# A change to a kernel

A Trainium2 kernel in raw Bass. Each change is traced through the code before it is run; then its result is given, and at the end why.

## The inputs

From the reference program:

~~~python
D_MODEL = 1024
BATCH = 1
SEQ = 512
DEPTH = 2
MIX_WIDTH = D_MODEL
GDN_HEADS = 4
GDN_DK = D_MODEL // 8
GDN_DV = D_MODEL // 8
GDN_CONV = 4
GDN_CHUNK = 64
GDN_QK = GDN_HEADS * GDN_DK
GDN_V = GDN_HEADS * GDN_DV
SC_WIDTH = D_MODEL // 4
SC_CONV = 3
DIFF_HEADS = 4
DIFF_DV = D_MODEL // 16
DIFF_DQK = DIFF_DV // 2
DIFF_QK = DIFF_HEADS * 2 * DIFF_DQK
DIFF_V = DIFF_HEADS * DIFF_DV
ATTN_BLOCK = 128
REL_BUCKETS = 32
REL_MAX_DIST = 128
PEER_HEADS = 8
PEER_KEYS = 128
PEER_EXPERTS = PEER_KEYS * PEER_KEYS
PEER_TOPK = 16
PEER_DKEY = D_MODEL // 4
PEER_BLOCK = 128
EPS = 1e-6
IN_SPLITS = (GDN_QK, GDN_QK, GDN_V, GDN_V, GDN_HEADS, GDN_HEADS,
             SC_WIDTH, SC_WIDTH, SC_WIDTH,
             DIFF_QK, DIFF_QK, DIFF_V)
IN_WIDTH = 2 * GDN_QK + 2 * GDN_V + 2 * GDN_HEADS + 3 * SC_WIDTH + 2 * DIFF_QK + DIFF_V
kernel_name = 'hybrid_gdn_shortconv_diffattn_peer'
_drawn_inputs = setup_inputs
def setup_inputs(seed: int = 0) -> dict:
    key = jax.random.key(seed)
    ks = jax.random.split(key, 20)
    f32 = jnp.float32
    def nrm(k, shape, scale):
        return jax.random.normal(k, shape, f32) * scale
    dt = jnp.exp(jax.random.uniform(ks[6], (DEPTH, GDN_HEADS), f32, math.log(1e-3), math.log(1e-1)))
    return {
        'x': nrm(ks[0], (BATCH, SEQ, D_MODEL), 1.0),
        'rel_bias': nrm(ks[1], (REL_BUCKETS, DIFF_HEADS), 0.5),
        'attn_norm': 1.0 + nrm(ks[2], (DEPTH, D_MODEL), 0.02),
        'w_in': nrm(ks[3], (DEPTH, D_MODEL, IN_WIDTH), D_MODEL ** -0.5),
        'gdn_conv': nrm(ks[4], (DEPTH, GDN_CONV, 2 * GDN_QK + GDN_V), GDN_CONV ** -0.5),
        'gdn_a_log': jnp.log(jax.random.uniform(ks[5], (DEPTH, GDN_HEADS), f32, 1.0, 16.0)),
        'gdn_dt_bias': dt + jnp.log(-jnp.expm1(-dt)),
        'gdn_out_norm': 1.0 + nrm(ks[7], (DEPTH, GDN_DV), 0.02),
        'sc_conv': nrm(ks[8], (DEPTH, SC_CONV, SC_WIDTH), SC_CONV ** -0.5),
        'diff_q_norm': 1.0 + nrm(ks[9], (DEPTH, DIFF_DQK), 0.02),
        'diff_k_norm': 1.0 + nrm(ks[10], (DEPTH, DIFF_DQK), 0.02),
        'diff_lambda': nrm(ks[11], (DEPTH, 4, DIFF_DQK), 0.1),
        'diff_subln': 1.0 + nrm(ks[12], (DEPTH, DIFF_DV), 0.02),
        'w_out': nrm(ks[13], (DEPTH, MIX_WIDTH, D_MODEL), MIX_WIDTH ** -0.5),
        'ffn_norm': 1.0 + nrm(ks[14], (DEPTH, D_MODEL), 0.02),
        'peer_wq': nrm(ks[15], (DEPTH, D_MODEL, PEER_HEADS * PEER_DKEY), D_MODEL ** -0.5),
        'peer_keys': nrm(ks[16], (DEPTH, PEER_HEADS, 2, PEER_KEYS, PEER_DKEY // 2), (PEER_DKEY // 2) ** -0.5),
        'peer_u': nrm(ks[17], (DEPTH, PEER_EXPERTS, D_MODEL), D_MODEL ** -0.5),
        'peer_v': nrm(ks[18], (DEPTH, PEER_EXPERTS, D_MODEL), 0.25),
    }
def setup_inputs(seed=0):
    import zlib
    import numpy as np
    out = dict(_drawn_inputs(seed))
    spreads = {}
    factors = {'gdn_out_norm': 3.085, 'diff_q_norm': 3.234, 'diff_k_norm': 3.213, 'diff_subln': 3.407}
    for name, (base, spread) in spreads.items():
        noise = np.random.default_rng([zlib.crc32(name.encode()), seed]).standard_normal(out[name].shape)
        drawn = base * np.exp(spread * noise) if base else spread * noise
        out[name] = jnp.asarray(drawn.astype(out[name].dtype))
    for name, factor in factors.items():
        out[name] = (out[name] * factor).astype(out[name].dtype)
    return out
~~~

## The kernel

This version passes the check below. Parts that the changes do not touch are left out, as marked.

~~~python
import math
from contextlib import ExitStack
import concourse.bass as bass
import numpy as np
from concourse import mybir
P = 128
D = 1024
SEQ = 512
DEPTH = 2
TILES = SEQ // P
PAIRS = DEPTH * TILES
KC = D // P
# ... lines 13 to 16 left out
IN_W = 3592
C_Z, C_B, C_A, C_SC, C_DQ, C_DV = 1536, 2048, 2052, 2056, 2824, 3336
BLK = IN_W // 8
BUCKETS = 32
# ... lines 21 to 32 left out
LEVELS = 7
WSLOTS = 4
# ... lines 35 to 41 stand in the diff
          + [n for h in range(1, 4) for n in (f"lg{h}0", f"lg{h}1", f"aT{h-1}", f"pv{h-1}")] + ["aT3", "pv3", "zT"]
          + ["op0", "op1", "mT0", "mT1"] + [f"wq{i}" for i in range(4)] + [f"qT{i}" for i in range(4)] + [f"sc{i}" for i in range(4)])
PLAN = ([("n0", 2, 0, 3), ("pj0", 2, 0, 1), ("pj1", 0, 2, 0), ("pj2", 0, 2, 0), ("pj3", 0, 2, 0), ("xT", 0, 1, 0), ("pj4", 0, 1, 0), ("pj5", 0, 1, 0), ("pj6", 0, 1, 0),
# ... lines 45 to 49 left out
def sequence(plan):
    out, n = [], {"V": 0, "U": 0}
    for name, v, u, _ in plan:
        for i in range(max(u, v)):
            for kind, k in (("V", v), ("U", u)):
                if i < k:
                    out.append((name, kind, n[kind]))
# ... lines 57 to 59 left out
SEQ_A, SEQ_TAIL = sequence(PLAN), sequence(TAIL)
PE_TAKES = [rows for _, v, _, rows in PLAN for _ in range(v)]
# ... lines 62 to 73 stand in the diff
    AX = mybir.AxisListType.X
    ctx = ExitStack()
    with ctx:
        def sb(name, cols, dt=f32):
            return ctx.enter_context(nc.sbuf_tensor(name, [P, cols], dt))
        def sem(name):
            return ctx.enter_context(nc.semaphore(name))
        hbuf = sb("hbuf", TILES * D)
        ring = sb("ring", SLOTS * UNIT * D)
        preA, preB = ring[:, 0:8 * D], ring[:, 8 * D:16 * D]
        wring = sb("wring", WSLOTS * 2048)
        nT = sb("nT", D)
        n2A = sb("n2A", D)
        n2U = sb("n2U", D)
        proj = sb("proj", IN_W)
        par = sb("par", P_W)
        state = sb("state", GH * P)
        strip = sb("strip", 4 * STRIP)
        keyT = sb("keyT", 2 * SEQ)
        vcache = sb("vcache", TILES * 256)
        ident = sb("ident", P)
        triu = sb("triu", P)
        ones = sb("ones", P)
        lmask = sb("lmask", LEVELS * P)
        iota16 = sb("iota16", TOPK)
        carry = sb("carry", PAIRS)
        hist = sb("hist", 12 * 3)
        shist = sb("shist", 2 * 2)
        diag = sb("diag", 2 * (UNIT - 1) * P)
# ... lines 103 to 108 stand in the diff
        step_names = ["dve_chain", "act_chain", "var_ready", "sd_ready", "par_loaded", "keys_loaded", "h_copied", "ssq_ready",
                      "normed", "conv_in", "conv_done", "silu_done", "gate_arg", "gate_exp", "gate_ln", "g_ready", "gc_ready",
# ... lines 111 to 117 stand in the diff
        step_sems = list(S.values()) + full + free
        row_in = [sem(f"row{r}") for r in range(SLOTS * UNIT)]
        usedU, usedV, usedVd, idx_ready, idxT_ready = sem("usedU"), sem("usedV_pe"), sem("usedV_dve"), sem("idx_ready"), sem("idxT_ready")
        wrow = [sem(f"weights{i}") for i in range(WSLOTS)]
        w_used = sem("w_used")
# ... lines 123 to 127 left out
        pro_chain, met = sem("pro_chain"), sem("steps_met")
        def v3(ap, b, c):
            return ap.rearrange("p (b c) -> p b c", b=b, c=c)
# ... lines 131 to 133 left out
        def layer(j):
            return j // TILES
        def cut(ap, size, i):
            return ap[:, bass.ds(i * size, size)]
        conv_x, conv_y, sT, xs, tapv = ar[:, 0:1572], ar[:, 1572:3108], ar[:, 3108:3876], ar[:, 3876:4136], ar[:, 4136:5672]
        sq, kb, qhT, khT, kbT, qgT = ar[:, 0:1024], ar[:, 1024:1536], ar[:, 1536:2048], ar[:, 2048:2560], ar[:, 2560:3072], ar[:, 3072:3584]
        et, lt, xm, mxa = ar[:, 3584:4096], ar[:, 4096:4608], ar[:, 4608:5120], ar[:, 5120:5632]
        mxb, tm = ar[:, 0:512], ar[:, 512:1024]
# ... lines 142 to 147 stand in the diff
        scores = proj[:, 0:2048]
        topv, topi, topf = proj[:, 2048:2304], proj[:, 2304:2560].bitcast(u32), proj[:, 2560:2816]
        best, pos, posx = proj[:, 2816:2944], proj[:, 2944:3072].bitcast(u32), proj[:, 3072:3200].bitcast(u32)
        posf, e0, e1 = proj[:, 3200:3328], proj[:, 3328:3456], proj[:, 3456:3584]
        ssq, var, sd, rstd = small[:, 0:16], small[:, 16:32], small[:, 32:48], small[:, 48:64]
# ... lines 153 to 161 left out
        vT = peer_v.rearrange("l e d -> (l e) d")
        def wslot(i, n):
# ... lines 164 to 174 stand in the diff
                for pos, (where, kind, n) in enumerate(seq):
                    if where == name and gathered and not (first and kind == "V" and n < SLOTS):
# ... lines 177 to 188 left out
        def _(sp):
            sp.dma_start(hbuf[:].rearrange("p (t d) -> p t d", t=TILES), x[0].rearrange("(t p) d -> p t d", p=P)).then_inc(pro_load, 16)
            sp.dma_start(preB[0:ROWS_OH, 0:GW], bucket_onehot).then_inc(pro_bias, 16)
            sp.dma_start(preB[0:BUCKETS, 1024:1028], rel_bias).then_inc(pro_bias, 16)
            for l in range(DEPTH):
                o = l * P_W
                for dst, src in ((PG, attn_norm[l]), (PG + D, ffn_norm[l]), (P_ON, gdn_out_norm[l]), (P_QG, diff_q_norm[l]),
                                 (P_QG + 32, diff_k_norm[l]), (P_SUB, diff_subln[l]), (P_NA, gdn_a_log[l]), (P_DT, gdn_dt_bias[l]),
                                 (2 * P_W + l * P - o, diff_lambda[l].rearrange("a b -> (a b)"))):
                    n = src.shape[0]
                    sp.dma_start(preA[:, o + dst:o + dst + n], src.partition_broadcast(P)).then_inc(pro_misc, 16)
# ... lines 200 to 209 stand in the diff
                        src, n, half, b = w_out_d, 512, i % 2, (i - 16) // 2
                    else:
                        src, n, half, b = wq_d, 512, i % 2, (i - 20) // 2
# ... lines 213 to 221 stand in the diff
            sp.wait_ge(out_done, 16)
        @block.gpsimd
        def _(pool):
            n = [0]
            def link(ins):
                n[0] += 1
                ins.then_inc(pro_pool, 1)
                pool.wait_ge(pro_pool, n[0])
            link(nc.gpsimd.memset(ident[:], 0.0))
            link(nc.gpsimd.affine_select(out=ident[:], in_=ident[:], compare_op=ALU.not_equal, fill=1.0, base=0, pattern=[[-1, P]], channel_multiplier=1))
# ... lines 232 to 244 left out
            def gather(t, first, seq, pos):
# ... lines 246 to 264 left out
                for r in range(UNIT):
# ... lines 266 to 270 left out
                    else:
                        table, idx = vT, idxU[:, UNIT * unit_of(n) + r:UNIT * unit_of(n) + r + 1]
# ... lines 273 to 278 stand in the diff
            schedule(pool, step)
            for pos in range(SLOTS):
                gather(PAIRS + 1, False, SEQ_TAIL, pos)
        @block.scalar
# ... lines 283 to 299 stand in the diff
            def root(n):
                roots[0] += 1
                act.wait_ge(S["var_ready"], roots[0])
                nc.scalar.activation(sd[:, 0:n], var[:, 0:n], ACT.Sqrt).then_inc(S["sd_ready"], 1)
            def diags(t, first, q):
                if q >= 2 and not (first and q < SLOTS + 2):
                    act.wait_ge(usedV, pe_count(t, q - 1))
                if q == SLOTS:
                    act.wait_ge(S["coef_ready"], 1)
                for r in range(PE_TAKES[q % NU]):
                    d, kk = (UNIT - 1) * (q % 2) + r, UNIT * unit_of(q) + r
                    nc.scalar.activation(diag[:, d * P:(d + 1) * P], ident[:], ACT.Copy, scale=coefV[:, kk:kk + 1]).then_inc(S["diag_ready"], 1)
            def stage_a(j, mix, u):
# ... lines 313 to 326 stand in the diff
                    empty(f"xT{i}", v3(conv_x, 12, 131)[:, 4 * i:4 * i + 4, 3:131], 512, src=lambda w: v3(w[:], 4, P))
                mix("xT")
                proj_out(4)
                act.wait_ge(S["gate_arg"], 1)
                nc.scalar.activation(beta, proj[:, C_B:C_B + 4], ACT.Sigmoid).then_inc(S["gb_sig"], 1)
                nc.scalar.activation(ga1, ga1, ACT.Exp).then_inc(S["gate_exp"], 1)
                proj_out(5)
# ... lines 334 to 339 stand in the diff
                proj_out(7)
                got("sT0", sT[:, 0:512])
                empty("sT1", sT[:, 512:768], 256)
                mix("conv")
                empty("gcum", small[:, 84:92], 8)
# ... lines 345 to 355 left out
                got("qhT", qhT)
                got("khT", khT)
                got("kbT", kbT)
                got("qgT", qgT)
                mix("X0")
                for m in range(1, LEVELS):
                    mix(f"L{m}")
                    if m == 3:
                        root(16)
                    if m == LEVELS - 1:
                        w = filled("dT")
# ... lines 367 to 373 stand in the diff
                got("vn", vnew)
                got("oo", osb)
                mix("sn")
                root(4)
                for h in range(4):
                    o = h * STRIP + 384
                    jj = j % TILES
                    nc.scalar.activation(win[:, 512 * h:512 * h + 512], strip[:, bass.ds(o - 128 * jj, 512)], ACT.Copy).then_inc(S["window_ready"], 1)
                got("yT", nT[:, 0:512])
# ... lines 383 to 385 left out
                for h in range(4):
                    for m in range(2):
                        act.wait_ge(S["lg_ready"], 2 * h + m + 1)
                        o = ((h % 2) * 2 + m) * 512
                        nc.scalar.activation(lgs[:, o:o + 512], lgs[:, o:o + 512], ACT.Exp, bias=lneg[:, 2 * h + m:2 * h + m + 1],
                                             accum_out=lsum[:, 2 * h + m:2 * h + m + 1]).then_inc(S["exp_ready"], 1)
                    if h:
                        mix(f"at{h}")
                        got(f"aT{h-1}", aTs[:, 512 * ((h - 1) % 2):512 * ((h - 1) % 2) + 512])
                        empty(f"pv{h-1}", od[:, 64 * (h - 1):64 * h], 64)
                got("aT3", aTs[:, 512:1024])
                empty("pv3", od[:, 192:256], 64)
                mix("pv3")
                root(4)
                empty("zT", nT[:, 768:1024], 256)
                mix("op0")
# ... lines 402 to 408 stand in the diff
                    got(f"mT{i}", nT[:, 512 * i:512 * i + 512])
                for i in range(4):
                    mix(f"wq{i}")
                    got(f"wq{i}", proj[:, 512 * i:512 * i + 512])
                for i in range(4):
                    got(f"qT{i}", qTp[:, 512 * i:512 * i + 512])
# ... lines 415 to 421 stand in the diff
                act.wait_ge(S["gates_arg"], 1)
                nc.scalar.activation(best, best, ACT.Exp).then_inc(S["gates_exp"], 1)
                mix("r8")
                mix("r9")
            def gelu():
                act.wait_ge(S["dots_done"], 1)
                nc.scalar.activation(hid[:], hid[:], ACT.Gelu).then_inc(S["gelu_ready"], 1)
# ... lines 429 to 434 stand in the diff
            for h in range(4):
                for q in range(2):
                    i = 2 * h + q
                    act.wait_ge(pro_pe, i + 1)
                    nc.scalar.activation(preB[:, 4096 + 512 * i:4096 + 512 * i + 512], work[i % 4][:], ACT.Copy).then_inc(pro_act, 1)
            act.wait_ge(pro_act, 8)
            for h in range(4):
                act.dma_start(strip_scr[h], preB[:, 4096 + h * GW:4096 + (h + 1) * GW]).then_inc(pro_scr, 16)
            for i in range(8):
                act.wait_ge(pro_pe, 9 + i)
                nc.scalar.activation(ar[:, 1024 + 512 * i:1536 + 512 * i], work[i % 4][:], ACT.Copy).then_inc(pro_keyT, 1)
# ... lines 446 to 453 left out
            for l in range(DEPTH):
                act.dma_start(par_scr[l], preA[:, l * P_W:(l + 1) * P_W]).then_inc(pro_scr, 16)
                act.dma_start(keys_scr[l], ar[:, 1024 + 2048 * l:1024 + 2048 * (l + 1)]).then_inc(pro_scr, 16)
            act.wait_ge(pro_scr, 128)
            for h in range(4):
                src = strip_scr[h].rearrange("p n -> (p n)")[127:127 + P * (GW - 1)].rearrange("(p n) -> p n", n=GW - 1)[:, 0:STRIP]
                act.dma_start(strip[:, h * STRIP:(h + 1) * STRIP], src).then_inc(pro_scr, 16)
            act.dma_start(par[:], par_scr[0]).then_inc(pro_scr, 16)
            act.wait_ge(pro_scr, 208)
            act.drain().then_inc(act_end, 1)
# ... lines 464 to 469 stand in the diff
                else:
                    mix("last_n")
                    gelu()
                    mix("last_v")
                finish(t + 1, a)
            schedule(act, step)
            for q in range(SLOTS):
                diags(PAIRS + 1, False, q)
# ... lines 478 to 491 stand in the diff
                for i, s in enumerate(blocks):
                    ins = nc.tensor.transpose(w[:, i * P:(i + 1) * P], s, ident[:])
                filled(name, ins)
            def blocks(ap, n):
                return [ap[:, i * P:(i + 1) * P] for i in range(n)]
            def heads(name, pairs):
                w = fill(name)
                for i, (l, r) in enumerate(pairs):
                    ins = nc.tensor.matmul(w[:, i * P:(i + 1) * P], l, r, start=True, stop=True)
                filled(name, ins)
            def rows_v(t, first, q, pos):
                m = unit_of(q)
                if m == 0 and not first:
                    pe.wait_ge(S["acc_read"], 1)
                for r in range(PE_TAKES[q]):
                    d, s = (UNIT - 1) * (q % 2) + r, UNIT * (pos % SLOTS) + r
                    pe.wait_ge(S["diag_ready"], PE_DONE[q] + r + 1 - (PE_DONE[SLOTS] if first else 0))
                    pe.wait_ge(row_in[s], row_count(t, pos))
                    for c in range(2):
# ... lines 511 to 543 stand in the diff
                pe.wait_ge(S["g_ready"], 1)
                w = fill("gcum")
                nc.tensor.matmul(w[:, 0:4], triu[:], g, start=True, stop=True)
                filled("gcum", nc.tensor.matmul(w[:, 4:8], ones[:], g, start=True, stop=True))
                pe.wait_ge(S["g_ready"], 2)
                heads("grow", [(gbc[:, h * P:(h + 1) * P], triu[:]) for h in range(GH)])
                pe.wait_ge(S["silu_done"], 1)
                for i in range(3):
                    flip(f"cN{i}", blocks(conv_y[:, 512 * i:512 * i + 512], 4))
# ... lines 553 to 591 left out
                for h in range(GH):
                    s = slice(h * P, (h + 1) * P)
                    nc.tensor.matmul(w[:, s], ttm[:, s], vb[:, s], start=True, stop=False)
                    ins = nc.tensor.matmul(w[:, s], nwT[:, s], state[:, s], start=False, stop=True)
# ... lines 596 to 599 left out
                for h in range(GH):
                    s = slice(h * P, (h + 1) * P)
                    nc.tensor.matmul(w[:, s], qgT[:, s], state[:, s], start=True, stop=False)
                    ins = nc.tensor.matmul(w[:, s], et[:, s], vnew[:, s], start=False, stop=True)
# ... lines 604 to 614 left out
                def values(h):
# ... lines 616 to 620 left out
                    for kt in range(TILES):
                        ins = nc.tensor.matmul(w[:, 0:64], aTs[:, 512 * (h % 2) + kt * P:512 * (h % 2) + (kt + 1) * P],
# ... lines 623 to 626 left out
                flip("yT", blocks(osb, 4))
# ... lines 628 to 635 left out
                flip("zT", blocks(od, 2))
                out_of("yT")
# ... lines 638 to 652 stand in the diff
                    flip(f"qT{i}", blocks(proj[:, 512 * i:512 * i + 512], 4))
                out_of("qT3")
                pe.wait_ge(S["keys_loaded"], 16)
                for i in range(4):
                    out_of(f"qT{i}")
# ... lines 658 to 672 left out
            for i in range(8):
# ... lines 674 to 676 left out
                for a in range(4):
                    b = 4 * i + a
                    ins = nc.tensor.transpose(work[i % 4][:, a * P:(a + 1) * P], wring[:, b * P:(b + 1) * P], ident[:])
                ins.then_inc(pro_pe, 1)
            for b in range(12):
                nc.tensor.transpose(work[4][:, b * 8:(b + 1) * 8], preB[0:8, 2048 + b * P:2048 + (b + 1) * P], ident[0:8, 0:8])
            for b in range(2):
                ins = nc.tensor.transpose(work[4][:, 128 + b * 8:134 + b * 8], preA[0:6, 5120 + b * P:5120 + (b + 1) * P], ident[0:6, 0:6])
            ins.then_inc(pro_pe, 1)
            pe.drain().then_inc(pe_end, 1)
# ... lines 687 to 692 stand in the diff
                else:
                    mix("last_n")
                    mix("last_v")
                pe.drain().then_inc(pe_end, 1)
                pe.wait_ge(step_go, t + 2)
                pe.sem_inc(met, 1)
            schedule(pe, step)
            for q in range(SLOTS):
                rows_v(PAIRS + 1, False, q, q)
        @block.vector
        def _(dve):
            count = {}
            V = nc.vector
            def link(ins, signal="dve_chain"):
                if isinstance(signal, str):
                    count[signal] = count.get(signal, 0) + 1
                    signal = (S[signal], count[signal])
# ... lines 710 to 723 stand in the diff
                V.tensor_scalar(var[:, 0:n], ssq[:, 0:n], 1.0 / width, EPS, ALU.mult, ALU.add).then_inc(S["var_ready"], 1)
                roots[0] += 1
                dve.wait_ge(S["sd_ready"], roots[0])
                link(V.reciprocal(rstd[:, 0:n], sd[:, 0:n]))
            def squares(tmp, ap, n, w):
                link(V.tensor_tensor(tmp, ap, ap, ALU.mult))
                link(V.tensor_reduce(ssq[:, 0:n], v3(tmp, n, w), AX, ALU.add))
            def dots(t, m, pos):
                for r in range(UNIT):
# ... lines 733 to 735 left out
                    V.tensor_tensor_reduce(out=rw, in0=rw, in1=n2U[:], scale=1.0, scalar=0.0, op0=ALU.mult, op1=ALU.add,
                                           accum_out=hid[:, kk:kk + 1]).then_inc(usedU, 1)
# ... lines 738 to 747 left out
            def top16(n, w, src, vals, inds, mix, r):
                for part in range(2):
                    o = 8 * part
                    for i in range(n):
                        ins = V.max(out=vals[:, 16 * i + o:16 * i + o + 8], in_=src[:, w * i:w * i + w])
                    link(ins)
                    mix(f"r{r + 3 * part}")
                    for i in range(n):
                        ins = V.max_index(out=inds[:, 16 * i + o:16 * i + o + 8], in_max=vals[:, 16 * i + o:16 * i + o + 8], in_values=src[:, w * i:w * i + w])
                    link(ins)
                    if part == 0:
                        mix(f"r{r + 1}")
                    if part == 0:
                        for i in range(n):
                            ins = V.match_replace(out=src[:, w * i:w * i + w], in_to_replace=vals[:, 16 * i:16 * i + 8],
                                                  in_values=src[:, w * i:w * i + w], imm_value=-3e38)
                        link(ins)
# ... lines 765 to 780 stand in the diff
                        sums_in(j)
                for i in range(3):
                    emptied(f"xT{i}")
                cw = v3(par[:, P_CW:P_CW + 48], 12, TAPS)
                def tap(t):
                    link(V.tensor_tensor(t3, x3[:, :, t:t + P], rep(cw[:, :, t], 2, P), ALU.mult))
                    link(V.tensor_tensor(y3, y3, t3, ALU.add), "conv_done" if t == TAPS - 1 else "dve_chain")
                link(V.tensor_tensor(y3, x3[:, :, 0:P], rep(cw[:, :, 0], 2, P), ALU.mult))
# ... lines 789 to 795 stand in the diff
                tap(2)
                mix("pj5")
# ... lines 798 to 803 left out
                link(V.tensor_tensor(g, g, par[:, P_NA:P_NA + 4], ALU.mult), "g_ready")
# ... lines 805 to 833 left out
                dve.wait_ge(S["gb_sig"], 1)
# ... lines 835 to 855 left out
                w, fr = filled("X0")
                link(V.tensor_tensor(v3(tm, 4, P), rep(ident[:], 1, 4), v3(w[:], 4, P), ALU.subtract), fr)
                filled("qgT")
                link(V.tensor_tensor(v3(ttm, 4, P), rep(ident[:], 1, 4), v3(mxa, 4, P), ALU.subtract), "TT_ready")
                dqk = proj[:, C_DQ:C_DQ + 512]
                for m in range(1, LEVELS):
                    if m + 1 < LEVELS:
# ... lines 863 to 868 stand in the diff
                        link(V.tensor_tensor(v3(dqk, 16, 32), v3(dqk, 16, 32), rep(rstd[:, 0:16], 2, 32), ALU.mult))
                        d4 = dqk.rearrange("p (a b c) -> p a b c", a=2, b=8)
                        link(V.tensor_tensor(d4, d4, rep(v3(par[:, P_QG:P_QG + 64], 2, 32), 2, 8), ALU.mult), "dqk_ready")
                    if m < LEVELS - 1:
                        w, fr = filled(f"D{m}")
                        link(V.tensor_tensor(tm, tm, w[:], ALU.subtract), fr)
                    w, fr = filled(f"DT{m}")
                    link(V.tensor_tensor(ttm, ttm, w[:], ALU.subtract), fr)
                mix("vn")
                w, fr = filled("sn")
# ... lines 879 to 920 left out
                for h in range(4):
                    emptied(f"pv{h}")
                squares(odsq, od, 4, 64)
                root(4, 64)
                link(V.tensor_tensor(v3(od, 4, 64), v3(od, 4, 64), rep(rstd[:, 0:4], 2, 64), ALU.mult))
                link(V.tensor_tensor(v3(od, 4, 64), v3(od, 4, 64), rep(par[:, P_SUB:P_SUB + 64], 1, 4), ALU.mult), "yd_ready")
                for i in range(2):
                    mix(f"op{i}")
                    w, fr = filled(f"op{i}", j)
# ... lines 930 to 936 stand in the diff
                for i in range(4):
                    mix(f"wq{i}")
                mix("sc")
                for i in range(4):
                    emptied(f"sc{i}")
# ... lines 942 to 973 left out
                    link(V.tensor_tensor(hh, hh, acc[i][:], ALU.add), "acc_read" if i else "dve_chain")
            def dots_out():
                dve.drain().then_inc(S["dots_done"], 1)
                V.tensor_copy(idxT[:], idxU[:, K - SLOTS * UNIT:K]).then_inc(idxT_ready, 1)
            def coefs():
                dve.wait_ge(S["gelu_ready"], 1)
                link(V.tensor_tensor(coefV[:], hid[:], gateU[:], ALU.mult), "coef_ready")
            def meet(t, first=False):
# ... lines 982 to 986 left out
                for s in step_sems:
# ... lines 988 to 993 stand in the diff
                if a:
                    stage_a(t, mix, gathered, first)
                    if gathered:
                        dve.wait_ge(usedV, pe_count(t, NU))
                        dve.sem_inc(met, 1)
                    V.tensor_copy(idxU[:], idxA[:]).then_inc(idx_ready, 1)
                    link(V.tensor_copy(n2U[:], n2A[:]))
                    link(V.tensor_copy(gateU[:], gateA[:]))
                else:
                    mix("last_n")
                    sums_in(t)
                    mix("last_u")
                    dots_out()
                    coefs()
                    mix("last_v")
                meet(t)
            n = [0]
            def plink(ins):
                n[0] += 1
                ins.then_inc(pro_chain, 1)
# ... lines 1014 to 1061 left out
def _bucket_onehot():
    half = BUCKETS // 2
# ... lines 1064 to 1072 left out
def kernel(**inputs):
    import numpy as _np
    import concourse.bacc as _bacc
    from concourse import mybir as _mybir
    from concourse.bass_utils import run_bass_kernel_spmd as _run
    nc = _bacc.Bacc("TRN2", target_bir_lowering=False, num_devices=1)
    arrays, args = {}, []
    for name in _INS + ["bucket_onehot"]:
        a = _np.ascontiguousarray(inputs[name] if name in inputs else _bucket_onehot())
        arrays[f"in_{name}"] = a
        args.append(nc.dram_tensor(f"in_{name}", a.shape, _mybir.dt.from_np(a.dtype), kind="ExternalInput").ap())
    args.append(nc.dram_tensor("out_0", (1, SEQ, D), _mybir.dt.float32, kind="ExternalOutput").ap())
# ... lines 1085 to 1090 stand in the diff
~~~

## The check

Each version is built for the chip and then run in the instruction-level simulator with its race detector on. The run must end, and the outputs must be finite and agree with the reference within bounds. A version can fail by a data race, a semaphore race, a deadlock, NaN or inf, wrong values, a read of memory that it has not written, or a refusal by the build. The simulator fills memory that was never written with NaN and refuses most reads of bytes that still belong to an earlier tile.

## Change 1, to the kernel above

~~~diff
--- before.py
+++ after.py
@@ -35,7 +35,10 @@
 W_ITEMS = 28
 PG, P_CW, P_SW, P_ON, P_QG, P_SUB, P_NA, P_DT, P_LAM, P_OFF = 0, 2048, 2096, 2102, 2230, 2294, 2358, 2362, 2366, 2367
 P_W = 2368
-GROUPS = (["nT0", "nT1"] + [f"pj{b}" for b in range(4)] + ["xT0", "xT1", "xT2"] + [f"pj{b}" for b in range(4, 8)] + ["sT0", "sT1", "gcum", "grow"]
+PROJ = {"solo": (["nT0", "nT1"] + [f"pj{b}" for b in range(4)], [f"pj{b}" for b in range(4, 8)]),
+        "lead": (["nT0", "nT1", "kT0", "kT1"] + [f"{n}{b}" for b in range(4) for n in ("pj", "pk")], [f"{n}{b}" for b in range(4, 8) for n in ("pj", "pk")]),
+        "follow": ([], [])}
+MIXERS = (["sT0", "sT1", "gcum", "grow"]
           + ["cN0", "cN1", "cN2", "qhT", "khT", "kbT", "kk", "qk", "qgT", "X0"]
           + [f"{n}{m}" for m in range(1, LEVELS - 1) for n in ("X", "D", "DT")] + ["dT", "X6", "DT6"]
           + ["wT", "vn", "oo", "sn", "lg00", "lg01", "yT"]
@@ -62,12 +65,18 @@
 PE_DONE = [sum(PE_TAKES[:q]) for q in range(NU + 1)]
 DVE_DONE = [UNIT * q - PE_DONE[q] for q in range(NU + 1)]
 BANKS = 6
-BANK = {n: (i % BANKS, i // BANKS + 1) for i, n in enumerate(GROUPS)}
-PRODUCTS = {**{f"pj{b}": 2 * b for b in range(8)}, **{f"op{b}": 16 + 2 * b for b in range(2)}, **{f"wq{b}": 20 + 2 * b for b in range(4)}}
-FULL = {n: sum(BANK[m][0] == BANK[n][0] and m not in PRODUCTS for m in GROUPS[:i + 1]) for i, n in enumerate(GROUPS)}
+TAIL_PRODUCTS = {**{f"op{b}": 16 + 2 * b for b in range(2)}, **{f"wq{b}": 20 + 2 * b for b in range(4)}}
+PRODUCTS = {"solo": {**{f"pj{b}": 2 * b for b in range(8)}, **TAIL_PRODUCTS}, "lead": {**{f"pk{b}": 2 * b for b in range(8)}, **TAIL_PRODUCTS},
+            "follow": TAIL_PRODUCTS}
+FIRST_ITEM = {"solo": 0, "lead": 0, "follow": 16}
+BANK, FULL = {}, {}
+for _mode, (_a, _b) in PROJ.items():
+    _g = _a + ["xT0", "xT1", "xT2"] + _b + MIXERS
+    BANK[_mode] = {n: (i % BANKS, i // BANKS + 1) for i, n in enumerate(_g)}
+    FULL[_mode] = {n: sum(i % BANKS == k % BANKS and m not in PRODUCTS[_mode] for k, m in enumerate(_g[:i + 1])) for i, n in enumerate(_g)}
 def build(nc, x, rel_bias, attn_norm, w_in, gdn_conv, gdn_a_log, gdn_dt_bias, gdn_out_norm, sc_conv, diff_q_norm,
           diff_k_norm, diff_lambda, diff_subln, w_out, ffn_norm, peer_wq, peer_keys, peer_u, peer_v,
-          bucket_onehot, out, strip_scr, keys_scr, par_scr):
+          bucket_onehot, out, strip_scr, keys_scr, par_scr, proj_scr):
     f32, i32, u32 = mybir.dt.float32, mybir.dt.int32, mybir.dt.uint32
     ALU = mybir.AluOpType
     ACT = mybir.ActivationFunctionType
@@ -103,6 +112,7 @@
         idxA, idxU, idxT = sb("idxA", K, i32), sb("idxU", K, i32), sb("idxT", SLOTS * UNIT, i32)
         gateA, gateU, hid, coefV = (sb(n, K) for n in ("gateA", "gateU", "hid", "coefV"))
         small = sb("small", 192)
+        spare = sb("spare", BLK)
         ar = sb("arena", 5672)
         work = [ctx.enter_context(nc.psum_tensor(f"work{b}", [P, 512], f32)) for b in range(BANKS)]
         acc = [ctx.enter_context(nc.psum_tensor(f"acc{b}", [P, 512], f32)) for b in range(2)]
@@ -111,7 +121,7 @@
                       "eg_ready", "et_arg", "et_ready", "qk_scaled", "kb_ready", "qg_ready", "kd_ready", "mx_ready", "TT_ready",
                       "at_ready", "wT_negated", "state_ready", "z_silu", "y_ready", "ysc_ready", "dqk_ready", "kv_stored", "window_ready",
                       "lg_ready", "exp_ready", "attn_ready", "yd_ready", "gates_arg", "gates_exp",
-                      "diag_ready", "dots_done", "gelu_ready", "coef_ready", "acc_read", "gb_sig"]
+                      "diag_ready", "dots_done", "gelu_ready", "coef_ready", "acc_read", "gb_sig", "stashed", "proj_loaded"]
         S = {n: sem(n) for n in step_names}
         full = [sem(f"bank_full{b}") for b in range(BANKS)]
         free = [sem(f"bank_free{b}") for b in range(BANKS)]
@@ -142,6 +152,7 @@
         ttm = proj[:, 0:512]
         gbc, nwT, vnew, osb = proj[:, 0:512], kbT, xm, mxa
         qn, kn, vb = proj[:, 0:512], proj[:, 512:1024], proj[:, 1024:1536]
+        nTk = ar[:, 3108:4132]
         win, lgs, aTs, qTa, dsq = ar[:, 0:2048], ar[:, 2048:4096], ar[:, 4096:5120], n2A[:, 0:256], n2A[:, 256:768]
         od, odsq = proj[:, 0:256], proj[:, 256:512]
         keysT, qTp, cand, onehot, junk = ar[:, 0:2048], ar[:, 2048:4096], ar[:, 0:2048], ar[:, 2048:4096], ar[:, 4096:5120]
@@ -164,11 +175,18 @@
             s = (i % WSLOTS) * 2048
             return wring[:, s:s + 4 * n].rearrange("p (k n) -> p k n", k=4)
         def schedule(eng, step):
-            step(0, True, False)
-            step(1, True, True, True)
-            with eng.Fori(2, PAIRS) as t:
-                step(t, True, True)
-            step(PAIRS, False, True)
+            step(0, "solo", False)
+            step(1, "solo", True, True)
+            with eng.Fori(2, PAIRS - 1, 2) as t:
+                step(t, "lead", True)
+                step(t + 1, "follow", True)
+            step(PAIRS, None, True)
+        def items_before(t, mode):
+            if mode == "solo":
+                return W_ITEMS * t
+            both = 2 * W_ITEMS - FIRST_ITEM["follow"]
+            return both // 2 * (t - int(mode == "follow")) + (2 * W_ITEMS - both) + (W_ITEMS if mode == "follow" else 0)
+        mode = ["solo"]
         def mixer(a, gathered, first, unit_u, unit_v):
             seq = SEQ_A if a else SEQ_TAIL
             def mix(name):
@@ -200,10 +218,10 @@
             sp.dma_start(preB[0:8, 2048:2048 + 1536], gdn_conv.rearrange("l t c -> (l t) c")).then_inc(pro_misc, 16)
             sp.dma_start(preA[0:6, 5120:5376], sc_conv.rearrange("l t c -> (l t) c")).then_inc(pro_misc, 16)
             sp.dma_start(v3(wring[:, 0:4096], 32, P), peer_keys.rearrange("l h p n d -> n (l h p) d")).then_inc(pro_key, 16)
-            def weights(j, first):
-                for i in range(W_ITEMS):
+            def weights(j, mode, first=False):
+                for i in range(FIRST_ITEM[mode], W_ITEMS):
                     if not (first and i < WSLOTS):
-                        sp.wait_ge(w_used, W_ITEMS * j + (i - WSLOTS + 1))
+                        sp.wait_ge(w_used, items_before(j, mode) + (i - FIRST_ITEM[mode] - WSLOTS + 1))
                     if i < 16:
                         src, n, half, b = w_in_d, BLK, i % 2, i // 2
                     elif i < 20:
@@ -213,9 +231,11 @@
                     sp.dma_start(wslot(i, n), src[bass.ds(layer(j), 1), :, 4 * half:4 * half + 4, n * b:n * b + n].rearrange("o p k n -> p (o k) n")
                                  ).then_inc(wrow[i % WSLOTS], 16)
             sp.wait_ge(pro_keyT, 8)
-            weights(0, True)
-            with sp.Fori(1, PAIRS) as j:
-                weights(j, False)
+            weights(0, "solo", True)
+            weights(1, "solo")
+            with sp.Fori(2, PAIRS - 1, 2) as j:
+                weights(j, "lead")
+                weights(j + 1, "follow")
             out_d = out[0].rearrange("(t p) d -> p t d", p=P)
             sp.wait_ge(out_ready, 1)
             sp.dma_start(out_d, hbuf[:].rearrange("p (t d) -> p t d", t=TILES)).then_inc(out_done, 16)
@@ -273,6 +293,7 @@
                     nc.gpsimd.indirect_dma_start(ring[:, s * D:(s + 1) * D], None, table,
                                                  bass.IndirectOffsetOnAxis(ap=idx, axis=0)).then_inc(row_in[s], 16)
             def step(t, a, gathered, first=False):
+                mode[0] = a
                 if gathered:
                     for pos in range(2 * NU):
                         gather(t, first, SEQ_A if a else SEQ_TAIL, pos)
@@ -283,17 +304,17 @@
         def _(act):
             now = [0]
             def filled(name):
-                b, o = BANK[name]
-                if name in PRODUCTS:
-                    act.wait_ge(w_used, W_ITEMS * now[0] + PRODUCTS[name] + 2)
+                b, o = BANK[mode[0]][name]
+                if name in PRODUCTS[mode[0]]:
+                    act.wait_ge(w_used, items_before(now[0], mode[0]) + PRODUCTS[mode[0]][name] - FIRST_ITEM[mode[0]] + 2)
                 else:
-                    act.wait_ge(full[b], FULL[name])
+                    act.wait_ge(full[b], FULL[mode[0]][name])
                 return work[b]
             def empty(name, dst, cols, scale=None, src=None):
                 w = filled(name)
                 s = w[:, 0:cols] if src is None else src(w)
                 kw = {} if scale is None else {"scale": scale}
-                nc.scalar.activation(dst, s, ACT.Copy, **kw).then_inc(free[BANK[name][0]], 1)
+                nc.scalar.activation(dst, s, ACT.Copy, **kw).then_inc(free[BANK[mode[0]][name][0]], 1)
             def got(name, dst):
                 empty(name, dst, 512)
             roots = [0]
@@ -313,14 +334,35 @@
                 now[0] = j
                 roots[0] = 0
                 mix("n0")
-                act.wait_ge(S["h_copied"], 1)
-                nc.scalar.activation(proj[:, 1024:2048], proj[:, 0:1024], ACT.Square, accum_out=ssq[:, 0:1]).then_inc(S["ssq_ready"], 1)
-                root(1)
-                for i in range(2):
-                    got(f"nT{i}", nT[:, 512 * i:512 * i + 512])
+                lead, follow = mode[0] == "lead", mode[0] == "follow"
+                if follow:
+                    act.dma_start(proj[:], proj_scr).then_inc(S["proj_loaded"], 16)
+                else:
+                    act.wait_ge(S["h_copied"], 1)
+                    nc.scalar.activation(proj[:, 1024:2048], proj[:, 0:1024], ACT.Square, accum_out=ssq[:, 0:1]).then_inc(S["ssq_ready"], 1)
+                    root(1)
+                if lead:
+                    act.wait_ge(S["h_copied"], 2)
+                    nc.scalar.activation(proj[:, 2048:3072], n2A[:], ACT.Square, accum_out=ssq[:, 0:1]).then_inc(S["ssq_ready"], 1)
+                    root(1)
+                if not follow:
+                    for i in range(2):
+                        got(f"nT{i}", nT[:, 512 * i:512 * i + 512])
+                if lead:
+                    for i in range(2):
+                        got(f"kT{i}", nTk[:, 512 * i:512 * i + 512])
                 def proj_out(b):
                     mix(f"pj{b}")
+                    if follow:
+                        return
                     empty(f"pj{b}", proj[:, b * BLK:(b + 1) * BLK], BLK)
+                    if lead:
+                        if b >= 3:
+                            act.wait_ge(S["stashed"], 16 * (b - 2))
+                        place = (n2A[:, 0:BLK], n2A[:, BLK:2 * BLK], spare[:])[b % 3]
+                        empty(f"pk{b}", place, BLK)
+                        act.wait_ge(free[BANK["lead"][f"pk{b}"][0]], BANK["lead"][f"pk{b}"][1])
+                        act.dma_start(proj_scr[:, b * BLK:(b + 1) * BLK], place).then_inc(S["stashed"], 16)
                 for b in range(4):
                     proj_out(b)
                 for i in range(3):
@@ -334,6 +376,8 @@
                 act.wait_ge(S["gate_arg"], 2)
                 nc.scalar.activation(ga2, ga1, ACT.Ln).then_inc(S["gate_ln"], 1)
                 proj_out(6)
+                if follow:
+                    act.wait_ge(S["proj_loaded"], 16)
                 act.wait_ge(S["conv_done"], 1)
                 nc.scalar.activation(conv_y, conv_y, ACT.Silu).then_inc(S["silu_done"], 1)
                 nc.scalar.activation(proj[:, C_Z:C_Z + 512], proj[:, C_Z:C_Z + 512], ACT.Silu).then_inc(S["z_silu"], 1)
@@ -367,7 +411,7 @@
                         jj = j % TILES
                         nc.scalar.activation(qTa, w[:, 0:256], ACT.Copy)
                         kdst = v3(keyT[:], 2, SEQ)[:, :, bass.ds(jj * P, P)]
-                        nc.scalar.activation(kdst, v3(w[:, 256:512], 2, P), ACT.Copy).then_inc(free[BANK["dT"][0]], 1)
+                        nc.scalar.activation(kdst, v3(w[:, 256:512], 2, P), ACT.Copy).then_inc(free[BANK[mode[0]]["dT"][0]], 1)
                         nc.scalar.activation(vcache[:, bass.ds(jj * 256, 256)], proj[:, C_DV:C_DV + 256], ACT.Copy).then_inc(S["kv_stored"], 1)
                     got(f"X{m}", xm)
                 empty("wT", nwT, 512, scale=-1.0)
@@ -402,7 +446,7 @@
                 mix("op1")
                 act.wait_ge(S["lg_ready"], 8)
                 act.dma_start(keysT, keys_scr[bass.ds(layer(j), 1)].rearrange("o p n -> p (o n)")).then_inc(S["keys_loaded"], 16)
-                act.wait_ge(S["h_copied"], 2)
+                act.wait_ge(S["h_copied"], {"solo": 2, "lead": 3, "follow": 1}[mode[0]])
                 nc.scalar.activation(junk, n2A[:], ACT.Square, accum_out=ssq[:, 0:1]).then_inc(S["ssq_ready"], 1)
                 root(1)
                 for i in range(2):
@@ -415,7 +459,7 @@
                 for i in range(4):
                     got(f"sc{i}", scores[:, 512 * i:512 * i + 512])
                 mix("sc")
-                act.wait_ge(S["normed"], 2)
+                act.wait_ge(S["normed"], {"solo": 2, "lead": 3, "follow": 1}[mode[0]])
                 act.dma_start(par[:], par_scr[bass.ds((layer(j + 1)) % DEPTH, 1)].rearrange("o p n -> p (o n)")).then_inc(S["par_loaded"], 16)
                 for i in range(1, 8):
                     mix(f"r{i}")
@@ -429,6 +473,8 @@
             def finish(t, a):
                 if a:
                     act.wait_ge(S["par_loaded"], 16)
+                if a == "lead":
+                    act.wait_ge(S["stashed"], 16 * 8)
                 act.drain().then_inc(act_end, 1)
                 act.wait_ge(step_go, t + 1)
                 act.sem_inc(met, 1)
@@ -464,6 +510,7 @@
             act.wait_ge(step_go, 1)
             act.sem_inc(met, 1)
             def step(t, a, gathered, first=False):
+                mode[0] = a
                 mix = mixer(a, gathered, first, lambda m, pos: None, lambda q, pos: diags(t, first, q))
                 if a:
                     stage_a(t, mix, gathered)
@@ -478,14 +525,14 @@
         @block.tensor
         def _(pe):
             def fill(name):
-                b, o = BANK[name]
+                b, o = BANK[mode[0]][name]
                 if o > 1:
                     pe.wait_ge(free[b], o - 1)
                 return work[b]
             def filled(name, ins):
-                ins.then_inc(full[BANK[name][0]], 1)
+                ins.then_inc(full[BANK[mode[0]][name][0]], 1)
             def out_of(name):
-                b, o = BANK[name]
+                b, o = BANK[mode[0]][name]
                 pe.wait_ge(free[b], o)
             def flip(name, blocks, cols=P):
                 w = fill(name)
@@ -511,33 +558,48 @@
                         ins = nc.tensor.matmul(acc[c][:], diag[:, d * P:(d + 1) * P], ring[:, s * D + 512 * c:s * D + 512 * c + 512],
                                                start=(m == 0 and r == 0), stop=(m == NU - 1 and r == PE_TAKES[q] - 1))
                     ins.then_inc(usedV, 1)
-            def product(j, name, i0, n):
-                w = fill(name)
-                for half in range(2):
-                    i = i0 + half
-                    pe.wait_ge(wrow[i % WSLOTS], 16 * (W_ITEMS // WSLOTS) * j + 16 * (i // WSLOTS + 1))
-                    for k in range(4):
-                        kc = 4 * half + k
-                        ins = nc.tensor.matmul(w[:, 0:n], nT[:, kc * P:(kc + 1) * P], wslot(i, n)[:, k, :], start=(kc == 0), stop=(kc == 7))
-                    ins.then_inc(w_used, 1)
+            def product(j, names, i0, n):
+                for name, left in zip(names, (nT, nTk)):
+                    w = fill(name)
+                    for half in range(2):
+                        i = i0 + half
+                        pe.wait_ge(wrow[i % WSLOTS], 16 // WSLOTS * items_before(j, mode[0]) + 16 * ((i - FIRST_ITEM[mode[0]]) // WSLOTS + 1))
+                        for k in range(4):
+                            kc = 4 * half + k
+                            ins = nc.tensor.matmul(w[:, 0:n], left[:, kc * P:(kc + 1) * P], wslot(i, n)[:, k, :], start=(kc == 0), stop=(kc == 7))
+                        if name == names[-1]:
+                            ins.then_inc(w_used, 1)
+                    if name != names[-1]:
+                        filled(name, ins)
             def stage_a(j, mix):
                 mix("n0")
-                pe.wait_ge(S["normed"], 1)
-                for i in range(2):
-                    flip(f"nT{i}", blocks(proj[:, 512 * i:512 * i + 512], 4))
-                for i in range(2):
-                    out_of(f"nT{i}")
+                lead, follow = mode[0] == "lead", mode[0] == "follow"
+                if follow:
+                    pe.wait_ge(S["proj_loaded"], 16)
+                else:
+                    pe.wait_ge(S["normed"], 1)
+                    for i in range(2):
+                        flip(f"nT{i}", blocks(proj[:, 512 * i:512 * i + 512], 4))
+                if lead:
+                    pe.wait_ge(S["normed"], 2)
+                    for i in range(2):
+                        flip(f"kT{i}", blocks(n2A[:, 512 * i:512 * i + 512], 4))
+                for n in {"solo": ("nT0", "nT1"), "lead": ("nT0", "nT1", "kT0", "kT1"), "follow": ()}[mode[0]]:
+                    out_of(n)
                 for b in range(8):
-                    product(j, f"pj{b}", 2 * b, BLK)
+                    if not follow:
+                        product(j, (f"pj{b}", f"pk{b}") if lead else (f"pj{b}",), 2 * b, BLK)
                     mix(f"pj{b}")
                     if b == 3:
-                        for i in range(4):
-                            out_of(f"pj{i}")
+                        if not follow:
+                            for i in range(4):
+                                out_of(f"pj{i}")
                         for i in range(3):
                             flip(f"xT{i}", blocks(proj[:, 512 * i:512 * i + 512], 4))
                         mix("xT")
-                for b in range(4, 8):
-                    out_of(f"pj{b}")
+                if not follow:
+                    for b in range(4, 8):
+                        out_of(f"pj{b}")
                 flip("sT0", blocks(proj[:, C_SC:C_SC + 512], 4))
                 flip("sT1", blocks(proj[:, C_SC + 512:C_SC + 768], 2))
                 mix("conv")
@@ -638,15 +700,15 @@
                 out_of("zT")
                 pe.wait_ge(S["ysc_ready"], 1)
                 for i in range(2):
-                    product(j, f"op{i}", 16 + 2 * i, 512)
+                    product(j, (f"op{i}",), 16 + 2 * i, 512)
                     mix(f"op{i}")
-                pe.wait_ge(S["normed"], 2)
+                pe.wait_ge(S["normed"], {"solo": 2, "lead": 3, "follow": 1}[mode[0]])
                 for i in range(2):
                     flip(f"mT{i}", blocks(n2A[:, 512 * i:512 * i + 512], 4))
                 for i in range(2):
                     out_of(f"mT{i}")
                 for i in range(4):
-                    product(j, f"wq{i}", 20 + 2 * i, 512)
+                    product(j, (f"wq{i}",), 20 + 2 * i, 512)
                     mix(f"wq{i}")
                 for i in range(4):
                     out_of(f"wq{i}")
@@ -687,6 +749,7 @@
             pe.wait_ge(step_go, 1)
             pe.sem_inc(met, 1)
             def step(t, a, gathered, first=False):
+                mode[0] = a
                 mix = mixer(a, gathered, first, lambda m, pos: None, lambda q, pos: rows_v(t, first, q, pos))
                 if a:
                     stage_a(t, mix)
@@ -710,14 +773,14 @@
                 ins.then_inc(signal[0], 1)
                 dve.wait_ge(*signal)
             def filled(name, j=None):
-                b, o = BANK[name]
-                if name in PRODUCTS:
-                    dve.wait_ge(w_used, W_ITEMS * j + PRODUCTS[name] + 2)
+                b, o = BANK[mode[0]][name]
+                if name in PRODUCTS[mode[0]]:
+                    dve.wait_ge(w_used, items_before(j, mode[0]) + PRODUCTS[mode[0]][name] - FIRST_ITEM[mode[0]] + 2)
                 else:
-                    dve.wait_ge(full[b], FULL[name])
+                    dve.wait_ge(full[b], FULL[mode[0]][name])
                 return work[b], (free[b], o)
             def emptied(name):
-                b, o = BANK[name]
+                b, o = BANK[mode[0]][name]
                 dve.wait_ge(free[b], o)
             roots = [0]
             def root(n, width):
@@ -765,16 +828,25 @@
                         mix(f"r{r + 2}")
             def stage_a(j, mix, u, first):
                 jj = j % TILES
-                link(V.tensor_copy(proj[:, 0:1024], cut(hbuf, D, jj)), "h_copied")
+                lead, follow = mode[0] == "lead", mode[0] == "follow"
+                if not follow:
+                    link(V.tensor_copy(proj[:, 0:1024], cut(hbuf, D, jj)), "h_copied")
                 mix("n0")
                 V.tensor_copy(ccur, cut(carry, 1, j))
                 V.tensor_copy(coff, par[:, P_OFF:P_OFF + 1])
                 x3, y3, t3 = v3(conv_x, 12, 131), v3(conv_y, 12, P), v3(tapv, 12, P)
                 link(V.tensor_copy(x3[:, :, 0:3], v3(hist[:], 12, 3)))
-                dve.wait_ge(S["ssq_ready"], 1)
-                root(1, D)
-                V.scalar_tensor_tensor(out=proj[:, 0:1024], in0=proj[:, 0:1024], scalar=rstd[:, 0:1], in1=par[:, PG:PG + D],
-                                       op0=ALU.mult, op1=ALU.mult).then_inc(S["normed"], 1)
+                if not follow:
+                    dve.wait_ge(S["ssq_ready"], 1)
+                    root(1, D)
+                    V.scalar_tensor_tensor(out=proj[:, 0:1024], in0=proj[:, 0:1024], scalar=rstd[:, 0:1], in1=par[:, PG:PG + D],
+                                           op0=ALU.mult, op1=ALU.mult).then_inc(S["normed"], 1)
+                if lead:
+                    link(V.tensor_copy(n2A[:], cut(hbuf, D, (j + 1) % TILES)), "h_copied")
+                    dve.wait_ge(S["ssq_ready"], 2)
+                    root(1, D)
+                    V.scalar_tensor_tensor(out=n2A[:], in0=n2A[:], scalar=rstd[:, 0:1], in1=par[:, PG:PG + D],
+                                           op0=ALU.mult, op1=ALU.mult).then_inc(S["normed"], 1)
                 for b in range(4):
                     mix(f"pj{b}")
                     if u and not first and b == 0:
@@ -789,7 +861,10 @@
                 tap(1)
                 mix("xT")
                 mix("pj4")
-                emptied("pj4")
+                if follow:
+                    dve.wait_ge(S["proj_loaded"], 16)
+                else:
+                    emptied("pj4")
                 link(V.tensor_tensor(xa, proj[:, C_A:C_A + 4], par[:, P_DT:P_DT + 4], ALU.add))
                 link(V.tensor_scalar(ga1, xa, -1.0, None, ALU.mult))
                 link(V.tensor_tensor(ga1, ga1, xa, ALU.min), "gate_arg")
@@ -863,6 +938,8 @@
                         level(m + 1)
                     mix(f"L{m}")
                     if m == 2:
+                        if lead:
+                            dve.wait_ge(S["stashed"], 16 * 8)
                         squares(dsq, dqk, 16, 32)
                     if m == 3:
                         root(16, 32)
@@ -930,7 +1007,7 @@
                     hh = hbuf[:, bass.ds(jj * D + 512 * i, 512)]
                     link(V.tensor_tensor(hh, hh, w[:], ALU.add), fr)
                 link(V.tensor_copy(n2A[:], cut(hbuf, D, jj)), "h_copied")
-                dve.wait_ge(S["ssq_ready"], 2)
+                dve.wait_ge(S["ssq_ready"], {"solo": 2, "lead": 3, "follow": 1}[mode[0]])
                 root(1, D)
                 link(V.scalar_tensor_tensor(out=n2A[:], in0=n2A[:], scalar=rstd[:, 0:1], in1=par[:, PG + D:PG + 2 * D],
                                             op0=ALU.mult, op1=ALU.mult), "normed")
@@ -988,6 +1065,7 @@
                     dve.sem_clear(s)
                 dve.sem_inc(step_go, 1)
             def step(t, a, gathered, first=False):
+                mode[0] = a
                 count.clear()
                 roots[0] = 0
                 mix = mixer(a, gathered, first, lambda m, pos: dots(t, m, pos), lambda q, pos: row_v(t, first, q, pos))
@@ -1085,6 +1163,7 @@
     args.append(nc.dram_tensor("strip_scr", (4, P, GW), _mybir.dt.float32).ap())
     args.append(nc.dram_tensor("keys_scr", (DEPTH, P, 2048), _mybir.dt.float32).ap())
     args.append(nc.dram_tensor("par_scr", (DEPTH, P, P_W), _mybir.dt.float32).ap())
+    args.append(nc.dram_tensor("proj_scr", (P, IN_W), _mybir.dt.float32).ap())
     build(nc, *args)
     r = _run(nc, [arrays], core_ids=[0])
     return r.results[0]["out_0"]
~~~

### Trace

1. The diff in order.
- GROUPS splits into PROJ and MIXERS; BANK, FULL and PRODUCTS become tables per mode (solo, lead, follow).
- `proj_scr` (DRAM, [128, 3592]) and `spare` (SBUF, 449 columns) are new. `stashed` and `proj_loaded` join S. `nTk = ar[:, 3108:4132]` is a new view of the arena.
- `schedule` runs steps 0 and 1 solo, then pairs (lead t, follow t+1). `items_before` replaces `W_ITEMS * j`. SP's `weights` skips items 0 to 15 in follow.
- ScalarE: a second Square, kT copies, pk copies into three places, stores to `proj_scr`, a load back in follow, and new waits in `finish`.
- TensorE: kT flips, products that give pj and pk from one weight item, and skips in follow.
- VectorE: a second norm into `n2A`, waits on `proj_loaded` and `stashed`, and counts per mode.
- The kernel wrapper adds the DRAM tensor.

2. Do pairs stay in one layer, and is the second tile's input final? `eng.Fori(2, PAIRS - 1, 2)` gives t = 2, 4, 6, hence (2,3), (4,5), (6,7). With TILES = 4 these are layers 0, 1, 1, so `par[:, PG:PG + D]` suits both tiles. Lead t = 4 copies hbuf tile (4+1)%4 = 1, belonging to pair 1. Its experts are gathered in steps 2 and 3, and `sums_in` runs in a step's b == 0 branch, so tile 1 is complete within step 3. The `meet` between steps separates that from step 4.

3. Do the weight counts agree? `both` = 56-16 = 40. Lead t=2: 20*2+16 = 56 = 28*2. Follow t=3: 20*2+16+28 = 84. Lead t=4: 80+16 = 96 = 84+12. Lead t=6: 136; follow t=7: 164. SP and TensorE use the same function. `16 // WSLOTS * items_before` at 56 is 224 = 16*14, fourteen earlier loads per slot; 84 gives 336 = 16*21. Item 16 in follow lands in slot 0 with 84 divisible by 4. The counts are consistent.

4. Are banks and full counts consistent in lead? The table order is nT0, nT1, kT0, kT1, pj0, pk0, and so on. TensorE issues nT, kT, then pj and pk alternately, and ScalarE empties in that order. pj is not in `PRODUCTS["lead"]`, and `if name != names[-1]: filled(name, ins)` raises full for it. pk raises `w_used` twice, the second on its last matmul; ScalarE waits for items + 2b + 2. The slot is released only by pk's reading, after pj's. Each product starts with kc == 0 on its own bank. This holds.

5. Is there a cycle at the lead's start? VectorE: h_copied 1, ssq wait 1, root, normed 1, then h_copied 2, ssq wait 2, root, normed 2. ScalarE: Square, root, Square, root, then nT copies. TensorE's nT flips themselves wait only for normed 1 and need no emptying by ScalarE of banks 0 and 1. No wait points back, so no cycle. ScalarE overwrites `ssq[:, 0:1]` only after root(1) has seen var_ready 1, which follows VectorE's read of it. The end-of-stage counts: lead 3, follow 1 match the number of h_copied, ssq_ready and normed increments.

6. Does `nTk` collide? conv_x ends at 1572, conv_y at 3108, tapv starts at 4136; nTk fills 3108:4132 and overlaps sT and part of xs. ScalarE writes sT after `full` of sT0, whose flips TensorE issues after pk7's matmuls, and the Trainium skill's TensorE page says matmuls complete in program order. When VectorE first writes xs is in lines left out, so that cannot be checked.

7. Who else touches `n2A` while it holds pk data? pk0 goes to n2A[:, 0:449] after `out_of("kT1")`, so the flips of n2A are finished. dsq = n2A[:, 256:768] is written after `dve.wait_ge(S["stashed"], 16 * 8)`. qTa is written after dT, for which the printed chain is m == 3's dqk_ready; the dT fill itself is left out. The wait for 128 is a total of all eight stores, hence unambiguous.

8. Does follow read proj only after the load? TensorE: `pe.wait_ge(S["proj_loaded"], 16)`. VectorE: the same before `xa`. ScalarE: beta's Sigmoid sits behind gate_arg, and the silu section waits itself. `finish` in lead waits for stashed 128 before the meet, so proj_scr is complete. One load, one value 16. Good.

9. Does `spare` fit? 449*4 = 1796 bytes. In words: hbuf 4096, ring 16384 (taking sixteen rows), wring 8192, nT/n2A/n2U 3072, proj 3592, par 2368, state 512, strip 3584 (STRIP 896 inferred), keyT and vcache 2048, constants 1296, small carriers 48, diag 768 (UNIT 4), indices 272, gates 512, small 192, arena 5672: 52608. With spare 53057 words = 212228 bytes, against about 208 KiB. It fits, if the inferred sizes are right.

10. Can the intermediate `stashed` waits be met by the wrong store? The lines are
`if b >= 3: act.wait_ge(S["stashed"], 16 * (b - 2))`,
`place = (n2A[:, 0:BLK], n2A[:, BLK:2 * BLK], spare[:])[b % 3]` and
`act.dma_start(proj_scr[...], place).then_inc(S["stashed"], 16)`.
By hand in t=2: b=0 stores from place 0, b=1 from place 1, b=2 from spare, none waited for. At b=3 ScalarE waits stashed >= 16 to reuse place 0. Three stores may be in flight, each worth 16. Value 16 can come from store 1 or 2, or from parts of all three, while store 0 still reads n2A[:, 0:449]. At b=4 the wait is 32, with stores 0 to 3 outstanding; b=7 waits 80 with seven issued.

11. Does anything order those stores? All are issued on ScalarE's queue, but the Trainium skill's DMA page says completion is not FIFO per issuing engine, and that two in-flight DMAs sharing a semaphore can fill each other's count; it asks for one semaphore per in-flight slot. `act.wait_ge(free[...pk...])` orders only the copy before its own store. No later wait covers it: `empty(f"pk{b}", place, BLK)` follows the ambiguous wait immediately. The kernel's other streams with reuse have one semaphore per slot (`row_in`, `wrow`), and `pro_scr` is waited on only at totals (128, 208). So the suspicion stands: different increments can meet the wait, and the overwrite of n2A behind it is unprotected too.

12. Weighing. Weight counts, banks, norms, follow's load and space hold on the printed lines. The fault is the shared `stashed` counter with three stores in flight, met first in step t = 2 at b = 3. The semaphore rule is broken on every schedule in which stores 1 and 2 are issued without store 0's completion known, and no wait ever establishes that. The data race on n2A is its consequence. In a simulator whose queue completes stores in order the values would still be right, so the forecast is a semaphore race, with a data-race report next, and a pass only if same-queue stores count as ordered.

Verdict before the run: it fails with a semaphore race (chance of passing: 17 in 100).

### Result

The version failed with a semaphore race.

~~~text
SemaphoreRace: Activation (I-5370) waits for semaphore $147 stashed >= 16, which can be met by Activation (I-5349) (incremented it to 16) and also by Activation (I-5365) (incremented it to 48): on hardware the wait may pass after either.
~~~

## Trying a fix

Steps 10 and 11 found it: at b=3 the wait `stashed >= 16` is met by the increments to 16 (I-5349) or 48 (I-5365) from different stores. A repair must count each of the three places separately, including both waits for 128.

~~~diff
--- before.py
+++ after.py
@@ -122,5 +122,5 @@
                       "at_ready", "wT_negated", "state_ready", "z_silu", "y_ready", "ysc_ready", "dqk_ready", "kv_stored", "window_ready",
                       "lg_ready", "exp_ready", "attn_ready", "yd_ready", "gates_arg", "gates_exp",
-                      "diag_ready", "dots_done", "gelu_ready", "coef_ready", "acc_read", "gb_sig", "stashed", "proj_loaded"]
+                      "diag_ready", "dots_done", "gelu_ready", "coef_ready", "acc_read", "gb_sig", "stashed0", "stashed1", "stashed2", "proj_loaded"]
         S = {n: sem(n) for n in step_names}
         full = [sem(f"bank_full{b}") for b in range(BANKS)]
@@ -359,9 +359,9 @@
                     if lead:
                         if b >= 3:
-                            act.wait_ge(S["stashed"], 16 * (b - 2))
+                            act.wait_ge(S[f"stashed{b % 3}"], 16 * (b // 3))
                         place = (n2A[:, 0:BLK], n2A[:, BLK:2 * BLK], spare[:])[b % 3]
                         empty(f"pk{b}", place, BLK)
                         act.wait_ge(free[BANK["lead"][f"pk{b}"][0]], BANK["lead"][f"pk{b}"][1])
-                        act.dma_start(proj_scr[:, b * BLK:(b + 1) * BLK], place).then_inc(S["stashed"], 16)
+                        act.dma_start(proj_scr[:, b * BLK:(b + 1) * BLK], place).then_inc(S[f"stashed{b % 3}"], 16)
                 for b in range(4):
                     proj_out(b)
@@ -475,5 +475,6 @@
                     act.wait_ge(S["par_loaded"], 16)
                 if a == "lead":
-                    act.wait_ge(S["stashed"], 16 * 8)
+                    for i in range(3):
+                        act.wait_ge(S[f"stashed{i}"], 16 * len(range(i, 8, 3)))
                 act.drain().then_inc(act_end, 1)
                 act.wait_ge(step_go, t + 1)
@@ -940,5 +941,6 @@
                     if m == 2:
                         if lead:
-                            dve.wait_ge(S["stashed"], 16 * 8)
+                            for i in range(3):
+                                dve.wait_ge(S[f"stashed{i}"], 16 * len(range(i, 8, 3)))
                         squares(dsq, dqk, 16, 32)
                     if m == 3:
~~~

Each place has at most one store in flight, since its next store follows the wait for the previous one. The totals are 48, 48 and 32, and S still clears all counters. Two more semaphores are used. The remaining risk is a hidden fault: `xs` overlaps the end of `nTk`, and VectorE's first write of `xs` stands in lines left out, perhaps before TensorE finishes pk7. A pass remains more likely than not. Chance of passing: 72 in 100.

The patched version passed the check.

The run confirms that the separate counters end the reported race; it was not run on a chip. The patch cures the fault and gives up no overlap. The cause's "must count each of the three places separately" is too strong: on the one counter, waiting for 48 at b=3 and for 96 at b=6 would also do, with less overlap, since each is the total of all stores issued by then. The wait at b=3 alone would not be enough, for at b=6 the count of 64 can again be filled by the stores of b=4 and b=5. VectorE's wait on `stashed2`, kept from the old total, is more than `dsq` needs, since `spare` lies outside n2A. The `xs` worry was a guess at left-out lines.

## Why change 1 failed

With stores that each add 16, as here, an increment that a wait did not count is safe only when it is ordered after the wait or after the increments that were counted. The increments of the stores of b = 1 and b = 2 are ordered after neither. The Trainium skill's DMA page asks for one semaphore per in-flight slot. Before the change there was no store to `proj_scr` and no reuse of a place to protect.

By the DMA page a chip could be harmed: some engines can finish two stores while others have not finished reading the first, so the first store's columns of `proj_scr` may receive values of b = 3, which ScalarE then copies into the same place.

The trace in hindsight. Steps 10 and 11 decided it, and both hold: step 10 by running b = 3 by hand with three stores in flight, step 11 by finding no order between them. Recounted and correct: the item bases 56, 84, 96, 136 and 164, the wait of 80 at b = 7 with seven stores issued, the `pro_scr` totals 128 and 208, and 212228 bytes.

Step 6 (first write of xs) and step 7 (the dT fill) rested on left-out lines, and step 9 on inferred sizes. The patched version keeps all three, so they stand in the simulator and the build; its pass does not settle steps 6 and 7 for a chip. The data-race report that step 12 expected next did not appear in any run: the patch orders the overwrite of n2A as well.

To carry over. When a change rotates several DMA stores through a few buffers, check that each buffer has its own completion semaphore, or that on a shared one every increment a wait does not count is ordered after the wait or after the increments it counts. A wait for the total of all stores issued before it, made by the engine that issues them all, meets this.
